# A change to a kernel

A Trainium2 kernel in raw Bass for eight cores. Each change is traced through the code before it is run; then its result is given, and at the end why.

## The inputs

From the reference program:

~~~python
D_MODEL = 1024
BATCH = 8
SEQ = 2048
DEPTH = 2
N_A_LAYERS = DEPTH // 2
N_B_LAYERS = DEPTH - N_A_LAYERS
HEAD_DIM = 64
RWKV_HEADS = D_MODEL // HEAD_DIM
DECAY_LORA = 64
AAA_LORA = 64
GATE_LORA = 160
ATTN_HEADS = D_MODEL // HEAD_DIM
KV_HEADS = 4
GROUP = ATTN_HEADS // KV_HEADS
WINDOW = 128
BLOCK = 128
D_FF = 2816
CONV_WIDTH = 3
RMS_EPS = 1e-6
GN_EPS = 64e-5
NEG_INF = -1e30
def setup_inputs(seed: int = 0) -> dict:
    key = jax.random.key(seed)
    ks = jax.random.split(key, 27)
    nrm = lambda k, shape, scale: jax.random.normal(k, shape, jnp.float32) * scale
    D, NA, NB = D_MODEL, N_A_LAYERS, N_B_LAYERS
    return {
        'x': nrm(ks[0], (BATCH, SEQ, D), 1.0),
        'norm_g': 1.0 + nrm(ks[1], (DEPTH, 4, D), 0.05),
        'mu': jax.random.uniform(ks[2], (NA, 6, D), jnp.float32),
        'w_rkv': nrm(ks[3], (NA, 3, D, D), D ** -0.5),
        'w_decay0': jax.random.uniform(ks[4], (NA, D), jnp.float32, -6.5, -1.5),
        'w_decay1': nrm(ks[5], (NA, D, DECAY_LORA), D ** -0.5),
        'w_decay2': nrm(ks[6], (NA, DECAY_LORA, D), 0.1 * DECAY_LORA ** -0.5),
        'a0': nrm(ks[7], (NA, D), 0.1),
        'a1': nrm(ks[8], (NA, D, AAA_LORA), D ** -0.5),
        'a2': nrm(ks[9], (NA, AAA_LORA, D), 0.5 * AAA_LORA ** -0.5),
        'g1': nrm(ks[10], (NA, D, GATE_LORA), D ** -0.5),
        'g2': nrm(ks[11], (NA, GATE_LORA, D), GATE_LORA ** -0.5),
        'k_k': 0.85 + nrm(ks[12], (NA, D), 0.05),
        'k_a': 1.0 + nrm(ks[13], (NA, D), 0.05),
        'r_k': nrm(ks[14], (NA, RWKV_HEADS, HEAD_DIM), 0.1),
        'gn_g': 1.0 + nrm(ks[15], (NA, D), 0.05),
        'gn_b': nrm(ks[16], (NA, D), 0.01),
        'w_o_rwkv': nrm(ks[17], (NA, D, D), D ** -0.5),
        'kv_g': 1.0 + nrm(ks[18], (D,), 0.05),
        'w_kv': nrm(ks[19], (D, 2 * KV_HEADS * HEAD_DIM), D ** -0.5),
        'w_q': nrm(ks[20], (NB, D, ATTN_HEADS * HEAD_DIM), D ** -0.5),
        'sinks': nrm(ks[21], (NB, ATTN_HEADS), 0.5),
        'w_o_attn': nrm(ks[22], (NB, ATTN_HEADS * HEAD_DIM, D), (ATTN_HEADS * HEAD_DIM) ** -0.5),
        'w_up': nrm(ks[23], (DEPTH, D, 2 * D_FF), D ** -0.5),
        'conv_w': nrm(ks[24], (DEPTH, CONV_WIDTH, 2 * D_FF), CONV_WIDTH ** -0.5),
        'conv_b': nrm(ks[25], (DEPTH, 2 * D_FF), 0.01),
        'w_down': nrm(ks[26], (DEPTH, D_FF, D), D_FF ** -0.5),
    }
~~~

## The kernel

This version passes the check below. Parts that the changes do not touch are left out, as marked.

~~~python
import numpy as np
import concourse.bass as bass
import concourse.mybir as mybir
from contextlib import ExitStack
from concourse.bass_utils import run_bass_kernel_spmd
F32 = mybir.dt.float32
BF16 = mybir.dt.bfloat16
AF = mybir.ActivationFunctionType
ALU = mybir.AluOpType
AX = mybir.AxisListType
T, D, DFF = 2048, 1024, 2816
NCST = 1352
# ... lines 13 to 856 left out
def tail(k):
# ... lines 858 to 943 left out
    def pe(e, w):
        def pre_stat(l, tg):
            w.wait_ge(a_fln, 4 * l + tg - 1)
            if l == 0 and tg == 2:
                w.wait_ge(a_zl, 4)
            if l == 1:
                w.wait_ge(a_pln, 3 if tg < 2 else 4)
                w.wait_ge(a_wo, 24 if tg < 2 else 32)
            for c in range(8):
                w.wait_ge(a_fsq, squared(l, tg) + c + 1)
                ins = e.matmul(k.bank(6 + tg % 2), k.onesb, sqs(l, tg, c), start=c == 0, stop=c == 7)
            ins.then_inc(p_fss, 1)
# ... lines 956 to 997 left out
        def down_stat(l, hf, oc, lo=0, hi=2):
# ... lines 999 to 1056 left out
                w.wait_ge(a_vv, min(2 * p + 6, 8))
                if p >= 2:
                    w.wait_ge(a_qq, 12)
                    w.wait_ge(a_pln, p)
            elif oc == 1:
                w.wait_ge(v_qq, min(5 * (p + 2) + 1, 20))
                w.wait_ge(a_wo, 8 * p)
            else:
                w.wait_ge(a_wo, 8 * p + oc - 1)
            for kk in range(8):
                ins = e.matmul(k.bank(6 + oc % 2), wo[:, kk, oc * 128:(oc + 1) * 128], oT[:, kk, :], start=kk == 0, stop=kk == 7)
            ins.then_inc(p_wo, 1)
        def post_stat(p):
            w.wait_ge(a_wo, 8 * p + 7)
            for c in range(8):
                w.wait_ge(g_osq, 8 * p + c + 1)
                ins = e.matmul(k.bank(6), k.onesb, sq[c], start=c == 0, stop=c == 7)
            ins.then_inc(p_post, 1)
        def scores(i):
            b, u, tg = i // 4, i % 4, i // 16
            w.wait_ge(a_P, i - 1)
            w.wait_ge(v_kk, 2 * tg + 2)
            w.wait_ge(a_qq, 3 * tg + 3)
            w.wait_ge(v_qq, 5 * tg + 5)
            w.wait_ge(g_ini, 1)
            w.wait_ge(v_ini, 3)
            banks = [S[i % 2][:, x * 512:(x + 1) * 512].rearrange("p (h s) -> p h s", h=2) for x in range(2)]
            for x in range(2):
                e.matmul(banks[x], k.identb, (amask0 if b == 0 else amask).unsqueeze(1).to_broadcast([128, 2, 256]), start=True, stop=False)
                e.matmul(banks[x][:, :, 0:1], k.onesb, skz[:, 4 * u + x:4 * u + x + 3:2].unsqueeze(2), start=False, stop=False)
            for j in range(2):
                for x in range(2):
                    sl = slice(x * 64, x * 64 + 64)
                    ins = e.matmul(banks[x][:, j, 1:256], qT[tg % 2][sl, 2 * u + j, (b % 4) * 128:(b % 4 + 1) * 128],
                                   kT[sl, u // 2, b * 128 + 1:(b + 2) * 128], start=False, stop=j == 1)
            ins.then_inc(p_sc, 1)
        def turn_p(i):
            w.wait_ge(a_P, i + 1)
            w.wait_ge(v_PT, i)
            for hh in range(4):
                for j in range(2):
                    ins = e.transpose(k.bankb(BPT, (hh * 2 + j) * 128, (hh * 2 + j + 1) * 128), Pb[i % 2][:, hh, j * 128:(j + 1) * 128], k.identb)
            ins.then_inc(p_PT, 1)
        def weighted(i):
            b, u = i // 4, i % 4
            w.wait_ge(v_PT, i + 1)
            w.wait_ge(v_o, i)
            w.wait_ge(a_oT, i // 4)
            w.wait_ge(a_vv, min(2 * (b // 4) + 2, 8))
            w.wait_ge(g_vz, 2 * (b // 4) + 2)
            for hh in range(4):
                x, j = hh // 2, hh % 2
                kv = (u // 2) * 2 + x
                out = k.bank(BO, (2 * j + x) * 65, (2 * j + x + 1) * 65)
                e.matmul(out, PT[i % 2][:, hh, 0, :], vz[:, (b - 1) % 10, kv, :], start=True, stop=False)
                ins = e.matmul(out, PT[i % 2][:, hh, 1, :], vt[:, b % 10, kv, :], start=False, stop=True)
            ins.then_inc(p_o, 1)
        def turn_o(b):
            w.wait_ge(v_o, 4 * b + 4)
            for c in range(8):
                ins = e.transpose(k.bankb(BO, c * 128, (c + 1) * 128), otok[b % 2][:, c * 128:(c + 1) * 128], k.identb)
            ins.then_inc(p_oT, 1)
        def z_out(q):
            tg, oc = q // 8, q % 8
            w.wait_ge(d_wo, 16)
            if q >= 4:
                w.wait_ge(v_zc if q % 2 == 0 else a_zc, q // 2 - 1)
            for kk in range(8):
                ins = e.matmul(k.bank(q % 4), wz[:, kk, oc * 128:(oc + 1) * 128], zT[:, kk, tg * 512:(tg + 1) * 512],
                               start=kk == 0, stop=kk == 7)
            ins.then_inc(p_zo, 1)
        def z_stat(q):
            tg, oc = q // 8, q % 8
            w.wait_ge(a_zl, tg - 1)
            if tg == 3:
                w.wait_ge(a_fln, 1)
            w.wait_ge(a_zq, q + 1)
            e.matmul(k.bank(zbank(tg)), k.onesb, zsq[q % 2], start=oc == 0, stop=oc == 7).then_inc(p_zs, 1)
        def layer(l):
            for hf in range(2):
# ... lines 1137 to 1143 stand in the diff
                    if 0 < oc < 7 or oc == 7 and hf == 0: down_stat(l, hf, oc - 1)
                    if l == 0 and hf == 1 and oc == 5: att_stat(0)
        for q in range(32):
            z_out(q)
            if q >= 3: z_stat(q - 3)
            if q == 23: pre_stat(0, 0)
        z_stat(29)
        z_stat(30)
        pre_stat(0, 1)
        z_stat(31)
        layer(0)
        att_keys(0, 0)
        down_stat(0, 1, 7, 1, 2)
        att_keys(0, 1)
        for j in range(2):
            att_values(0, j)
        for c in range(8):
            att_queries(0, c)
        att_stat(1)
        for s in range(NB + 3):
            t, l = s // 16, s % 16
            if s < NB: scores(s)
            if s % 4 == 2 and s >= 6: turn_o((s - 6) // 4)
            if 1 <= s <= NB: turn_p(s - 1)
            if 2 <= s <= NB + 1: weighted(s - 2)
            if t < 3:
                if l == (2 if t == 0 else 0):
                    att_keys(t + 1, 0)
                    att_keys(t + 1, 1)
                if l == (3 if t == 0 else 1):
                    att_values(t + 1, 0)
                    att_values(t + 1, 1)
                    att_queries(t + 1, 0)
            if 1 <= t <= 3 and 2 <= l <= 5:
                out_proj(t - 1, 2 * l - 4)
                out_proj(t - 1, 2 * l - 3)
            if 1 <= t <= 3 and l == 7: post_stat(t - 1)
            if t < 3 and 7 <= l <= 13: att_queries(t + 1, l - 6)
            if t < 2 and l == 14: att_stat(t + 2)
            if s == NB - 7: pre_stat(1, 0)
            if s == NB: pre_stat(1, 1)
        for oc in range(8):
            out_proj(3, oc)
        layer(1)
        down_stat(1, 1, 7, 1, 2)
    def act(e, w):
        def pre_square(l, tg, c):
            if l == 0:
                w.wait_ge(v_zx, 8 * tg + c + 1)
                if tg >= 2:
                    w.wait_ge(p_zo, 32)
            else:
                w.wait_ge(v_xx, 8 * tg + 8)
                w.wait_ge(p_vv, 8)
                w.wait_ge(p_qq, 32)
                if tg >= 2:
                    w.wait_ge(p_wo, 32)
            e.activation(sqs(l, tg, c), X(tg, c), AF.Square).then_inc(a_fsq, 1)
        def pre_rstd(l, tg):
            w.wait_ge(p_fss, 4 * l + tg + 1)
            if l == 0:
                w.wait_ge(g_zn, 32 if tg >= 2 else 0)
                w.wait_ge(v_fh, 8 * (tg - 1))
            else:
                w.wait_ge(v_hh, 32)
                w.wait_ge(v_fh, 32 + 8 * min(tg, 2))
            e.activation(rr(l, tg), k.bank(6 + tg % 2), AF.Ln, bias=k.eps_rms, scale=1.0 / D).then_inc(a_fln, 1)
            w.wait_ge(a_fln, 4 * l + tg + 1)
            e.activation(rr(l, tg), rr(l, tg), AF.Exp, scale=-0.5).then_inc(a_frs, 1)
        def bias(l, hf, n):
            H = 2 * l + hf
            N, ch = 44 * H + n, chan(n)
            w.wait_ge(g_G, 22 * H + n // 2 - 1)
            if l == 0 and hf == 0:
                w.wait_ge(v_zx, 16)
            w.wait_ge(p_up, N + 1)
            e.activation(cv[n % 4], pair(hf, n), AF.Identity, bias=cb(l, ch), scale=cw(l, 2, ch)).then_inc(a_cv, 1)
        def gelu(l, hf, n):
            H = 2 * l + hf
            w.wait_ge(v_cv, 44 * H + n + 1)
# ... lines 1224 to 1226 left out
            w.wait_ge(v_do, q + 1)
            w.wait_ge(p_ds, q - 3)
            e.activation(osq[q % 4], O(hf, oc, g), AF.Square).then_inc(a_dq, 1)
        def down_rstd(l, hf, g):
            H = 2 * l + hf
            w.wait_ge(p_ds, 16 * H + 15 + g)
            w.wait_ge(v_fh, 32 * l + 32)
            w.wait_ge(g_dm, 16 * H)
            e.activation(r[g], k.bank(6 + g), AF.Ln, bias=k.eps_rms, scale=1.0 / D).then_inc(a_dl, 1)
            w.wait_ge(a_dl, 2 * H + g + 1)
            e.activation(r[g], r[g], AF.Exp, scale=-0.5).then_inc(a_dr, 1)
        def att_norm(n):
            w.wait_ge(p_pre, n + 1)
            w.wait_ge(v_hh, 8 * n)
            w.wait_ge(a_stg, 24)
            e.activation(rs, k.bank(bk6(n)), AF.Ln, bias=k.eps_rms, scale=1.0 / D).then_inc(a_ln, 1)
            w.wait_ge(a_ln, n + 1)
            e.activation(rs, rs, AF.Exp, scale=-0.5).then_inc(a_rs, 1)
        def post_norm(p):
            w.wait_ge(p_post, p + 1)
            w.wait_ge(g_or, 8 * p)
            e.activation(pr, k.bank(6), AF.Ln, bias=k.eps_rms, scale=1.0 / D).then_inc(a_pln, 1)
            w.wait_ge(a_pln, p + 1)
            e.activation(pr, pr, AF.Exp, scale=-0.5).then_inc(a_pr, 1)
        def att_values(n, j):
            b = (4 * n + 2 * j) % 10
            w.wait_ge(p_vv, 2 * n + j + 1)
            w.wait_ge(p_o, 16 * n + 8 * j - 32)
            w.wait_ge(g_vz, 2 * n + j - 4)
            e.activation(vt[:, b:b + 2, :, 0:64], k.bank(bk6(n) + 1 - j).rearrange("p (b h f) -> p b h f", b=2, h=4), AF.Copy).then_inc(a_vv, 1)
        def att_queries(n, c):
            w.wait_ge(p_qq, 8 * n + c + 1)
            w.wait_ge(p_sc, 16 * n - 16)
            if n == 1 and c >= 4:
                w.wait_ge(g_dm, 32)
            e.activation(qT[n % 2][:, c, :], k.bank(bk6(n)), AF.Copy, scale=0.125).then_inc(a_qq, 1)
        def softmax(i):
            w.wait_ge(v_mx, i + 1)
            w.wait_ge(p_PT, i - 1)
            for hh in range(4):
                ins = e.activation(Pb[i % 2][:, hh, :], S[i % 2][:, hh * 256:(hh + 1) * 256], AF.Exp, bias=nm[i % 4][:, hh:hh + 1])
            ins.then_inc(a_P, 1)
        def out_copy(p, oc):
            w.wait_ge(p_wo, 8 * p + oc + 1)
            w.wait_ge(v_xx, 8 * p)
            w.wait_ge(v_dx, 32)
            e.activation(o[:, oc, :], k.bank(6 + oc % 2), AF.Copy).then_inc(a_wo, 1)
        def turn_o(b):
            w.wait_ge(p_oT, b + 1)
            w.wait_ge(p_wo, 8 * (b // 4))
            e.activation(oT[:, :, (b % 4) * 128:(b % 4 + 1) * 128], k.bankb(BO).rearrange("p (c t) -> p c t", c=8), AF.Copy).then_inc(a_oT, 1)
        def stage(i):
            w.wait_ge(d_stg[i % 2], 16 * (i // 2 + 1))
            if i < 16:
                w.wait_ge(v_dx, 16)
                out, gain = wq[:, i // 2, (i % 2) * 512:(i % 2 + 1) * 512], k.pcol(4, i // 2)
            else:
                w.wait_ge(g_G, 44)
                out, gain = wkv[:, i - 16, :], k.pcol(21, i - 16)
            e.activation(out, stg[i % 2], AF.Copy, scale=gain).then_inc(a_stg, 1)
        def z_copy(q):
            w.wait_ge(p_zo, q + 1)
            if q >= 24:
                w.wait_ge(v_zx, q - 23)
            e.activation(yo[q // 8][q % 8], k.bank(q % 4), AF.Copy).then_inc(a_zc, 1)
        def z_square(q):
            if q % 2 == 0:
                w.wait_ge(v_zc, q // 2 + 1)
            else:
                w.wait_ge(a_zc, q // 2 + 1)
            w.wait_ge(p_zs, q - 1)
            e.activation(zsq[q % 2], yo[q // 8][q % 8], AF.Square).then_inc(a_zq, 1)
        def z_rstd(tg):
            w.wait_ge(p_zs, 8 * tg + 8)
            w.wait_ge(g_zn, 8 * tg)
            e.activation(zr, k.bank(zbank(tg)), AF.Ln, bias=k.eps_rms, scale=1.0 / D).then_inc(a_zl, 1)
            w.wait_ge(a_zl, tg + 1)
            e.activation(zr, zr, AF.Exp, scale=-0.5).then_inc(a_zr, 1)
        def layer(l):
            for hf in range(2):
# ... lines 1307 to 1315 stand in the diff
                    if l == 0 and hf == 1 and 26 <= n < 42: stage(n - 26)
                    if n % 2 == 1: gelu(l, hf, n - 1)
                for oc in range(8):
                    if l == 0 and hf == 1 and oc < 4:
                        stage(16 + 2 * oc)
                        stage(17 + 2 * oc)
                    for g in range(2):
                        down_square(l, hf, oc, g)
                    if l == 0 and hf == 1 and oc == 5: att_norm(0)
            down_rstd(l, 1, 0)
            down_rstd(l, 1, 1)
        for q in range(32):
            if q % 2 == 1: z_copy(q)
            z_square(q)
            if q in (10, 18, 26): z_rstd(q // 8 - 1)
            if 13 <= q < 21: pre_square(0, 0, q - 13)
            if q == 25: pre_rstd(0, 0)
            if q >= 24: pre_square(0, 1, q - 24)
        pre_rstd(0, 1)
        layer(0)
        for j in range(2):
            att_values(0, j)
        for c in (2, 4, 6):
            att_queries(0, c)
        att_norm(1)
        for s in range(NB + 3):
            t, l = s // 16, s % 16
            if s % 4 == 2 and s >= 6: turn_o((s - 6) // 4)
            if s < NB: softmax(s)
            if 1 <= t <= 3 and 2 <= l <= 5:
                out_copy(t - 1, 2 * l - 4)
                out_copy(t - 1, 2 * l - 3)
            if t < 3:
                if l == (3 if t == 0 else 1):
                    att_values(t + 1, 0)
                    att_values(t + 1, 1)
                if l in (8, 10, 12): att_queries(t + 1, l - 6)
            if 1 <= t <= 3 and l == 7: post_norm(t - 1)
            if t < 2 and l == 14: att_norm(t + 2)
            if t == 3: pre_square(1, l // 8, l % 8)
            if s == NB - 6: pre_rstd(1, 0)
            if s == NB + 1: pre_rstd(1, 1)
        for oc in range(8):
            out_copy(3, oc)
        layer(1)
    def dve(e, w):
        def scaled(l, tg, c):
            w.wait_ge(a_frs, 4 * l + tg + 1)
            if l == 1:
                w.wait_ge(p_qq, 32)
                if tg >= 2:
                    w.wait_ge(p_wo, 32)
            elif tg >= 2:
                w.wait_ge(p_zo, 32)
            e.scalar_tensor_tensor(hF[tg // 2][:, c, (tg % 2) * 512:(tg % 2 + 1) * 512], X(tg, c), k.pcol(4 * l + 2, c), rr(l, tg),
                                   ALU.mult, ALU.mult).then_inc(v_fh, 1)
        def conv(l, hf, n):
            H = 2 * l + hf
            N, ch, C, ps = 44 * H + n, chan(n), cv[n % 4], pair(hf, n)
            w.wait_ge(a_cv, N + 1)
            e.scalar_tensor_tensor(C[:, 1:1024], ps[:, 0:1023], cw(l, 1, ch), C[:, 1:1024], ALU.mult, ALU.add).then_inc(v_c1, 1)
            w.wait_ge(v_c1, N + 1)
            e.scalar_tensor_tensor(C[:, 2:1024], ps[:, 0:1022], cw(l, 0, ch), C[:, 2:1024], ALU.mult, ALU.add)
            if hf == 0:
                e.tensor_copy(halo[:, ch, :], ps[:, 1022:1024]).then_inc(v_cv, 1)
            else:
                w.wait_ge(v_hc, 4 * l + 4)
                e.tensor_tensor(C[:, 0:2], C[:, 0:2], hc[:, ch, :], ALU.add).then_inc(v_cv, 1)
        def halo_parts(l):
            w.wait_ge(v_cv, 44 * 2 * l + 44)
            e.tensor_tensor(hc[:, :, 0], halo[:, :, 0], cwa(l, 0), ALU.mult).then_inc(v_hc, 1)
            e.tensor_tensor(hx, halo[:, :, 1], cwa(l, 1), ALU.mult).then_inc(v_hc, 1)
            e.tensor_tensor(hc[:, :, 1], halo[:, :, 1], cwa(l, 0), ALU.mult).then_inc(v_hc, 1)
            w.wait_ge(v_hc, 4 * l + 3)
            e.tensor_tensor(hc[:, :, 0], hc[:, :, 0], hx, ALU.add).then_inc(v_hc, 1)
        def down_copy(l, hf, oc, g):
            H = 2 * l + hf
            if hf == 1 and oc == 7 and g == 0:
                w.wait_ge(p_d7, l + 1)
            else:
                w.wait_ge(p_dn, 8 * H + oc + 1)
            e.tensor_copy(O(hf, oc, g), down_bank(hf, oc, g)).then_inc(v_do, 1)
        def update(l, hf, g, oc):
            x = X(2 * hf + g, oc)
            w.wait_ge(g_dm, 16 * (2 * l + hf) + (5 if l == 1 and hf == 1 else 8) * g + oc + 1)
            e.scalar_tensor_tensor(x, O(hf, oc, g), k.pcol(4 * l + 3, oc), x, ALU.mult, ALU.add).then_inc(v_dx, 1)
        def att_scaled(n, lo=0, hi=8):
            w.wait_ge(a_rs, n + 1)
            w.wait_ge(p_qq, 8 * n)
            for c in range(lo, hi):
                e.tensor_tensor(hA[:, c, :], X(n, c), rs, ALU.mult).then_inc(v_hh, 1)
        def att_keys(n, g):
            w.wait_ge(p_kk, 2 * n + g + 1)
            e.tensor_copy(kT[:, g, 128 + n * 512:128 + (n + 1) * 512], k.bank(bk6(n) + 1 - g)).then_inc(v_kk, 1)
        def att_queries(n, c):
            w.wait_ge(p_qq, 8 * n + c + 1)
            w.wait_ge(p_sc, 16 * n - 16)
            if n == 1 and c >= 4:
                w.wait_ge(g_dm, 32)
            e.tensor_scalar(qT[n % 2][:, c, :], k.bank(bk6(n) + 1), 0.125, None, ALU.mult).then_inc(v_qq, 1)
        def maximum(i):
            w.wait_ge(p_sc, i + 1)
            w.wait_ge(a_P, i - 3)
            e.tensor_reduce(nm[i % 4], S[i % 2].rearrange("p (h s) -> p h s", h=4), AX.X, ALU.max, negate=True).then_inc(v_mx, 1)
        def turn_p(i):
            w.wait_ge(p_PT, i + 1)
            w.wait_ge(p_o, i - 1)
            e.tensor_copy(PT[i % 2].rearrange("p h j q -> p (h j q)"), k.bankb(BPT)).then_inc(v_PT, 1)
        def weighted(i):
            b, u = i // 4, i % 4
            O = k.bank(BO, 0, 260).rearrange("p (j x f) -> p j x f", j=2, x=2)
            w.wait_ge(p_o, i + 1)
            w.wait_ge(v_o, i - 3)
            e.reciprocal(rd[i % 4].rearrange("p (j x) -> p j x", j=2), O[:, :, :, 64]).then_inc(v_rd, 1)
            w.wait_ge(v_rd, i + 1)
            w.wait_ge(p_oT, b - 1)
            e.tensor_tensor(otok[b % 2][:, u * 256:(u + 1) * 256].rearrange("p (j x f) -> p j x f", j=2, x=2),
                            O[:, :, :, 0:64],
                            rd[i % 4].rearrange("p (j x) -> p j x", j=2).unsqueeze(3).to_broadcast([128, 2, 2, 64]),
                            ALU.mult).then_inc(v_o, 1)
        def att_update(p, oc):
            w.wait_ge(g_or, 8 * p + oc + 1)
            e.scalar_tensor_tensor(X(p, oc), o[:, oc, :], k.pcol(5, oc), X(p, oc), ALU.mult, ALU.add).then_inc(v_xx, 1)
        def z_copy(q):
            w.wait_ge(p_zo, q + 1)
            if q >= 24:
                w.wait_ge(v_zx, q - 23)
            e.tensor_copy(yo[q // 8][q % 8], k.bank(q % 4)).then_inc(v_zc, 1)
        def z_update(tg, oc):
            w.wait_ge(d_x[tg], 32)
            w.wait_ge(g_zn, 8 * tg + oc + 1)
            e.scalar_tensor_tensor(X(tg, oc), yo[tg][oc], k.pcol(1, oc), X(tg, oc), ALU.mult, ALU.add).then_inc(v_zx, 1)
        def last(g, oc):
            w.wait_ge(a_dr, 6 + g + 1)
            e.scalar_tensor_tensor(O(1, oc, g), O(1, oc, g), k.pcol(7, oc), r[g], ALU.mult, ALU.mult).then_inc(v_lo, 1)
            w.wait_ge(v_lo, 3 * g + oc - 4)
            e.tensor_tensor(X(2 + g, oc), X(2 + g, oc), O(1, oc, g), ALU.add).then_inc(v_ly, 1)
        def layer(l):
# ... lines 1454 to 1463 stand in the diff
                    for g in range(2):
                        w.wait_ge(v_dx, 16 * (2 * l + hf))
                        down_copy(l, hf, oc, g)
                    if l == 0 and hf == 1 and oc == 5: att_scaled(0)
        for q in range(32):
            if q % 2 == 0: z_copy(q)
            if 12 <= q < 20: z_update(0, q - 12)
            if 22 <= q < 30: z_update(1, q - 22)
            if q >= 26: scaled(0, 0, q - 26)
        for c in range(6, 8):
            scaled(0, 0, c)
        for c in range(8):
            scaled(0, 1, c)
        z_update(2, 0)
        layer(0)
        e.tensor_copy(skb, sinks)
        e.memset(skz, 0.0).then_inc(v_ini, 1)
        w.wait_ge(v_ini, 1)
        e.tensor_tensor(skf, sinks, skb, ALU.subtract)
        e.tensor_copy(skz[0:1, :], skb[0:1, :]).then_inc(v_ini, 1)
        w.wait_ge(v_ini, 2)
        e.tensor_copy(skz[32:33, :], skf[32:33, :]).then_inc(v_ini, 1)
        for g in range(2):
            att_keys(0, g)
        for i, c in enumerate((0, 1, 3, 5, 7)):
            att_queries(0, c)
            if i > 0:
                update(0, 1, 0, 2 * i - 2)
                update(0, 1, 0, 2 * i - 1)
        for s in range(NB + 3):
            t, l = s // 16, s % 16
            if s < NB: maximum(s)
            if 1 <= s <= NB: turn_p(s - 1)
            if 2 <= s <= NB + 1: weighted(s - 2)
            if s < 2: att_scaled(1, 4 * s, 4 * s + 4)
            if 2 <= s < 10: update(0, 1, 1, s - 2)
            if t < 3:
                if l == (2 if t == 0 else 0):
                    att_keys(t + 1, 0)
                    att_keys(t + 1, 1)
                if l == (3 if t == 0 else 1): att_queries(t + 1, 0)
                if l in (7, 9, 11, 13): att_queries(t + 1, l - 6)
            if 1 <= t <= 3 and 8 <= l <= 15: att_update(t - 1, l - 8)
            if t < 2 and l == 15: att_scaled(t + 2)
            if t == 3 and 11 <= l <= 14:
                scaled(1, 0, 2 * l - 22)
                scaled(1, 0, 2 * l - 21)
        for c in range(8):
            scaled(1, 1, c)
        layer(1)
        for g in range(2):
            last(g, 5)
            update(1, 1, g, 0)
            last(g, 6)
            for oc in range(1, 3):
                update(1, 1, g, oc)
            last(g, 7)
            for oc in range(3, 5):
                update(1, 1, g, oc)
        w.wait_ge(v_dx, 58)
        w.wait_ge(v_ly, 6)
    def pool(e, w):
        def up_load(l, hf, n):
            H = 2 * l + hf
            if n >= 42:
                w.wait_ge(p_up, 44 * H + n - 2)
            elif n >= 6:
                w.wait_ge(p_up, 44 * H + n - 5)
            elif hf == 1:
                w.wait_ge(p_dn, 8 * H if n >= 3 else 8 * H - 1)
            elif l == 0:
                w.wait_ge(v_zx, 17 if n == 5 else 0)
            else:
                if n < 4:
                    w.wait_ge(p_sc, 48)
                else:
                    w.wait_ge(p_post, 4)
            e.dma_start(out=wup[slot(n)], in_=d["w_up"][l, chan(n), :, :, :]).then_inc(d_wup[slot(n)], 16)
        def down_load(l, hf, oc):
            H = 2 * l + hf
            if oc == 0:
                w.wait_ge(p_up, 44 * H + 39)
            elif oc == 1:
                w.wait_ge(p_up, 44 * H + 44)
            else:
                w.wait_ge(p_dn, 8 * H + oc - 1)
            e.dma_start(out=wdn[oc % 2], in_=d["w_down"][l, oc, :, :, :]).then_inc(d_wdn[oc % 2], 16)
        def gated(l, hf, i):
            H = 2 * l + hf
            w.wait_ge(a_ge, 22 * H + i + 1)
            w.wait_ge(v_cv, 44 * H + 2 * i + 2)
            w.wait_ge(p_dn, 8 * H)
            if l == 0 and hf == 0:
                w.wait_ge(p_zo, 32)
                w.wait_ge(v_zx, 24 if i >= 16 else 0)
            if l == 1 and hf == 0:
                w.wait_ge(p_wo, 32)
                if i >= 19:
                    w.wait_ge(p_post, 4)
                    w.wait_ge(g_or, 32)
            b = 2 * (i % 2)
            e.tensor_tensor(G[:, i, :], cv[b], cv[b + 1], ALU.mult).then_inc(g_G, 1)
        def normed(l, hf, g, oc):
            w.wait_ge(a_dr, 2 * (2 * l + hf) + g + 1)
            e.tensor_tensor(O(hf, oc, g), O(hf, oc, g), r[g], ALU.mult).then_inc(g_dm, 1)
        def att_squares(n):
            w.wait_ge(p_pre, n)
            w.wait_ge(p_post, n - 2)
            w.wait_ge(v_dx, 8 * n + 8)
            if n == 0:
                w.wait_ge(g_G, 44)
            else:
                w.wait_ge(p_dn, 16)
                w.wait_ge(a_stg, 24)
            for c in range(8):
                e.tensor_tensor(hA[:, c, :] if n == 0 else sq[c], X(n, c), X(n, c), ALU.mult).then_inc(g_sq, 1)
        def att_values(n, j):
            b = (4 * n + 2 * j) % 10
            w.wait_ge(a_vv, 2 * n + j + 1)
            w.wait_ge(p_o, 16 * n + 8 * j - 28)
            e.tensor_scalar(vz[:, b:b + 2, :, 0:64], vt[:, b:b + 2, :, 0:64], no_first, None, ALU.mult).then_inc(g_vz, 1)
        def out_square(p, oc):
            w.wait_ge(a_wo, 8 * p + oc + 1)
            w.wait_ge(p_pre, min(p + 3, 4))
            w.wait_ge(p_post, p)
            e.tensor_tensor(sq[oc], o[:, oc, :], o[:, oc, :], ALU.mult).then_inc(g_osq, 1)
        def out_norm(p, oc):
            w.wait_ge(a_pr, p + 1)
            w.wait_ge(g_osq, 8 * p + 8)
            e.tensor_tensor(o[:, oc, :], o[:, oc, :], pr, ALU.mult).then_inc(g_or, 1)
        def z_norm(tg, oc):
            w.wait_ge(a_zr, tg + 1)
            e.tensor_tensor(yo[tg][oc], yo[tg][oc], zr, ALU.mult).then_inc(g_zn, 1)
        def layer(l):
# ... lines 1598 to 1605 stand in the diff
                    if n == 40: down_load(l, hf, 0)
                    if n == 43: down_load(l, hf, 1)
                    if n % 2 == 1: gated(l, hf, n // 2)
                    if hf == 1 and 4 <= n < 20: normed(l, 0, (n - 4) // 8, (n - 4) % 8)
                for oc in range(2, 8):
                    down_load(l, hf, oc)
                    if l == 0 and hf == 1 and oc == 5: att_squares(0)
                if hf == 0:
                    for n in range(5):
                        up_load(l, 1, n)
        for n in range(5):
            up_load(0, 0, n)
        for tg in range(2):
            for oc in range(8):
                z_norm(tg, oc)
        w.wait_ge(v_fh, 16)
        z_norm(2, 0)
        layer(0)
        w.wait_ge(p_dn, 16)
        e.memset(kT[:, :, 0:128], 0.0)
        e.memset(vz[:, 9, :, 0:64], 0.0)
        e.memset(vt[:, :, :, 64:65], 1.0)
        e.memset(vz[:, :, :, 64:65], 1.0).then_inc(g_ini, 1)
        att_squares(1)
        for oc in range(8):
            normed(0, 1, 0, oc)
        for j in range(2):
            att_values(0, j)
        for oc in range(8):
            normed(0, 1, 1, oc)
        for s in range(NB + 3):
            t, l = s // 16, s % 16
            if s == 8:
                w.wait_ge(v_dx, 24)
                e.dma_start(out=wo, in_=d["w_o_attn"][:, :, :]).then_inc(d_woa, 16)
            if t < 3 and l == (3 if t == 0 else 1):
                att_values(t + 1, 0)
                att_values(t + 1, 1)
            if 1 <= t <= 3 and 2 <= l <= 5:
                out_square(t - 1, 2 * l - 4)
                out_square(t - 1, 2 * l - 3)
            if 1 <= t <= 3 and l == 8:
                for oc in range(8):
                    out_norm(t - 1, oc)
            if t < 2 and l == 9: att_squares(t + 2)
            if t == 3 and l == 1:
                for n in range(4):
                    up_load(1, 0, n)
        for oc in range(8):
            out_square(3, oc)
        up_load(1, 0, 4)
        layer(1)
        for g in range(2):
            for oc in range(5):
                normed(1, 1, g, oc)
        w.wait_ge(g_dm, 58)
    def sp(e, w):
        load_x(k, e, w, d_x, lambda tg: None)
        w.wait_ge(v_zx, 24)
        for i in range(24):
            w.wait_ge(a_stg, i - 1)
            src = d["w_q"][:, i // 2, (i % 2) * 512:(i % 2 + 1) * 512] if i < 16 else d["w_kv"][:, i - 16, :]
            e.dma_start(out=stg[i % 2], in_=src).then_inc(d_stg[i % 2], 16)
        for hf in range(2):
            for g in range(2):
                tg = 2 * hf + g
                for oc in ((0, 1, 2, 3, 4, 5, 6, 7) if hf == 0 else (5, 0, 6, 1, 2, 7, 3, 4)):
                    if hf == 1 and oc >= 5:
                        w.wait_ge(v_ly, 3 * g + oc - 4)
                    else:
                        w.wait_ge(v_dx, 32 + 16 * hf + (5 if hf else 8) * g + oc + 1)
                    e.dma_start(out=d["y"][oc * 128:(oc + 1) * 128, tg * 512:(tg + 1) * 512], in_=X(tg, oc)).then_inc(d_y, 16)
        w.wait_ge(d_y, 16 * 32)
    k.run(pe=pe, act=act, dve=dve, pool=pool, sp=sp)
def build():
    nc = bass.Bass("TRN2", target_bir_lowering=False)
    dram = {}
    def din(name, shape):
        dram[name] = nc.dram_tensor(name, list(shape), F32, kind="ExternalInput").ap()
    din("x", [4, 128, 8, 512]); din("cst", [128, NCST]); din("par", [128, NPAR]);
# ... lines 1686 to 1694 left out
        before = list(k.sems)
# ... lines 1696 to 1773 left out
~~~

## The check

Each version is built for the chip and then run in the instruction-level simulator with its race detector on. The run must end, and the outputs must be finite and agree with the reference within bounds. A version can fail by a data race, a semaphore race, a deadlock, NaN or inf, wrong values, a read of memory that it has not written, or a refusal by the build. The simulator fills memory that was never written with NaN and refuses most reads of bytes that still belong to an earlier tile. The race detector takes semaphore waits and drains, with what follows from them, as order. Queue order serves between TensorE's matmuls and transposes, except in the row-tile case below; on another engine it does not order a compute instruction's write after an earlier compute instruction's read, whatever the distance. It also counts as data races, when nothing orders them, two engines on one PSUM bank and 32-partition quadrant, reads included; two matmuls from different row tiles of one tiling mode into one bank and quadrant; and two Pool instructions in which different Q7 cores both read or both write the same 16 partitions, the cores being counted from each operand's start partition. A wait on an engine's compute instruction covers its earlier compute instructions. Most reads of SBUF or PSUM bytes last written under another tensor's name are refused, padding included.

## Change 1, to the kernel above

~~~diff
--- before.py
+++ after.py
@@ -1137,7 +1137,7 @@
                 for n in range(44):
                     up(l, hf, n)
                     if l == 1 and hf == 0 and n == 0: post_stat(3)
-                    if hf == 0 and n in (18, 26): pre_stat(l, 2 + (n - 18) // 8)
+                    if hf == 0 and n in (22, 30): pre_stat(l, 2 + (n - 22) // 8)
                     if hf == 1 and n == 0: down_stat(l, 0, 7)
                 for oc in range(8):
                     down(l, hf, oc)
@@ -1307,9 +1307,9 @@
                 for n in range(44):
                     bias(l, hf, n)
                     if l == 1 and hf == 0 and n == 0: post_norm(3)
-                    if l == 0 and hf == 0 and n == 7: z_rstd(3)
-                    if hf == 0 and 10 <= n < 26: pre_square(l, 2 + (n - 10) // 8, (n - 10) % 8)
-                    if hf == 0 and n in (19, 27): pre_rstd(l, 2 + (n - 19) // 8)
+                    if l == 0 and hf == 0 and n == 11: z_rstd(3)
+                    if hf == 0 and 14 <= n < 30: pre_square(l, 2 + (n - 14) // 8, (n - 14) % 8)
+                    if hf == 0 and n in (23, 31): pre_rstd(l, 2 + (n - 23) // 8)
                     if hf == 1 and n == 0:
                         down_rstd(l, 0, 0)
                         down_rstd(l, 0, 1)
@@ -1454,10 +1454,12 @@
             for hf in range(2):
                 for n in range(44):
                     conv(l, hf, n)
-                    if l == 0 and hf == 0 and 1 <= n < 16: z_update(2 + n // 8, n % 8)
+                    if l == 0 and hf == 0 and 1 <= n < 24 and n % 3 > 0:
+                        i = 2 * (n // 3) + n % 3
+                        if i < 16: z_update(2 + i // 8, i % 8)
                     if l == 1 and hf == 0 and 2 <= n < 10: att_update(3, n - 2)
-                    if hf == 0 and 21 <= n < 29: scaled(l, 2, n - 21)
-                    if hf == 0 and 29 <= n < 37: scaled(l, 3, n - 29)
+                    if hf == 0 and 25 <= n < 33: scaled(l, 2, n - 25)
+                    if hf == 0 and 33 <= n < 41: scaled(l, 3, n - 33)
                     if hf == 1 and 8 <= n < 24: update(l, 0, (n - 8) // 8, (n - 8) % 8)
                 if hf == 0: halo_parts(l)
                 for oc in range(8):
@@ -1598,8 +1600,9 @@
             for hf in range(2):
                 for n in range(44):
                     if n + 5 < 44: up_load(l, hf, n + 5)
-                    if l == 0 and hf == 0 and n < 7: z_norm(2, n + 1)
-                    if l == 0 and hf == 0 and 7 <= n < 15: z_norm(3, n - 7)
+                    if l == 0 and hf == 0 and n < 23 and n % 3 < 2:
+                        i = 2 * (n // 3) + n % 3 + 1
+                        if i < 16: z_norm(2 + i // 8, i % 8)
                     if l == 1 and hf == 0 and n < 2:
                         for oc in range(4):
                             out_norm(3, 4 * n + oc)
~~~

### Trace

1. The diff, hunk by hunk.
 - PE `layer`: `pre_stat(l, 2)` and `pre_stat(l, 3)` move from after `up` 18 and 26 to after 22 and 30 (banks 6 and 7, `p_fss`).
 - ACT `layer`: `z_rstd(3)` moves from n=7 to 11 (`zr`, `a_zl`, `a_zr`). `pre_square` moves from n=10..25 to 14..29 (`sqs`, `a_fsq`). `pre_rstd` moves from 19, 27 to 23, 31 (`rr`, `a_fln`, `a_frs`).
 - DVE `layer`: the layer 0 `z_update` calls are thinned to n%3>0 (X, `yo`, `v_zx`). `scaled` moves from 21..36 to 25..40 (`hF[1]`, `v_fh`).
 - Pool `layer`: `z_norm` is thinned to n%3<2 (`yo`, `zr`, `g_zn`).
 No buffer, shape or instruction form is new.

2. Does the new index on DVE cover every item once, in order? `i = 2 * (n // 3) + n % 3` with n%3 of 1 or 2: n=1→1, 2→2, 4→3, 5→4, 10→7, 11→8, 20→14, 22→15, 23→16, the last excluded by `if i < 16`. Items 1..15 appear once each, and item 0 is `z_update(2, 0)` before `layer(0)`. `v_zx` therefore still reaches 32, and `2 + i // 8, i % 8` gives (2,1)..(2,7), (3,0)..(3,7).

3. The same for Pool: `i = 2 * (n // 3) + n % 3 + 1` with n%3 of 0 or 1: n=0→1, 1→2, 3→3, 4→4, 9→7, 10→8, 19→14, 21→15, 22→16 excluded. Items 1..15 once each; item 0 is the earlier `z_norm(2, 0)`. `g_zn` ends at 32 as before.

4. `z_rstd(3)` overwrites `zr`. It waits `g_zn` >= 24, which is `z_norm(2, 7)` at Pool n=9, and `p_zs` >= 32, which `z_stat(31)` gives before PE enters `layer(0)`. `z_norm(3, 0)` waits `a_zr` >= 4. So every old reader of `zr` precedes the write, and the new readers follow the Exp.

5. Can this exchange deadlock now that Pool asks at n=10 while ACT answers at n=11? Pool at n=10 is past `gated(4)`, so `g_G` is 5; `bias(11)` needs `g_G` >= 11//2-1 = 4. `bias(11)` also needs `p_up` >= 12. Load 11 was issued at Pool n=6, and `up_load(15)` precedes the blocked `z_norm`. On DVE, conv 8, 9 and 10 come before the first blocked item, `z_update(3, 0)` at n=11, and conv 11 precedes that too. `z_update(2, 7)` at n=10 needs only `g_zn` 24 from Pool n=9. `gated(4)` needs `gelu(8)`, which ACT issues at n=9. The body of `up` is left out, so its bank waits are not visible; waits on convs up to 10 would be met. The chain opens.

6. The general pairing: `z_update` item i at DVE n needs `z_norm` item i at Pool n-1 (1/0, 2/1, 4/3, 11/10, 22/21). Pool enters trip n-1 after `gated` of pairs complete by n-2, which needs at most `v_cv` n-1, i.e. conv n-2. DVE has then passed that conv. The `up_load` of Pool trip n-1 is number n+4 and needs `p_up` >= n-1, i.e. up n-2. None of these waits points forward.

7. Squares. `pre_square(0, 2, c)` at ACT n=14+c waits `v_zx` 17+c; the last is 24, DVE n=10. `pre_square(0, 3, c)` at n=22+c waits 25+c: c=0 is met at DVE n=11, c=7 (ACT n=29) at DVE n=22. Each DVE trip is earlier than the ACT trip that needs it, so ACT does not hold up the convs that DVE must run.

8. PE stalls. `pre_stat(0, 2)` follows up 22 and needs all tg=2 squares, the last at ACT n=21. `bias(21)` needs up 21, already issued. It also waits `a_zl` 4 (ACT n=11) and `a_fln` 1, which frees bank 6. `pre_stat(0, 3)` follows up 30, with squares ending at ACT n=29 and `bias(29)` needing up 29. Neither blocks its own supplier, and `start=c == 0` still opens each statistics group.

9. `pre_rstd(0, 2)` at ACT n=23 waits `p_fss` 3, `v_fh` 8 and `g_zn` 32. `z_norm(3, 7)` is at Pool n=21, before `gated(10)`, after `gated(9)`. `gated(9)` needs `gelu(18)`, from ACT n=19, and conv 19. DVE at trip 19 or earlier waits at most for `z_update` item 13, supplied at Pool n=18. The wait is met. For tg=3 at n=31: `p_fss` 4 comes after up 30, and `v_fh` 16 was met before the layer.

10. `scaled(0, 2, c)` at DVE n=25..32 waits `a_frs` 3, from ACT n=23; tg=3 at 33..40 waits `a_frs` 4, from ACT n=31. Is `sqs` overwritten early? The definition of `sqs` is left out. If the squares share `hF[1]`, the tg=3 squares (22..29) and tg=2 scalings (25..32) keep the same offsets as before the shift, and `a_frs` follows `p_fss`. All the scalings precede conv 41, so a later chain through `v_cv` of 42 or more covers them, and `down_rstd` additionally waits `v_fh` 32*l+32.

11. Who may overwrite `yo[3]`, now read until DVE n=22 rather than 15? `z_copy` with `w.wait_ge(v_zx, q - 23)` suggests that it shares bytes with `yo[0]`. Allocation lines are left out. The visible reuse waits are `v_zx` 16 in `bias`, 17 in `up_load(5)`, and 24 in `gated` and `sp`. These are satisfied by tg 0..2 and never asked tg=3 to finish, so they admit a write while tg=3 is still live; the thresholds themselves carry the same dependencies after the spread. Anything behind the first `p_dn` increment needs `g_G` 22, hence conv 43, hence the end of `z_update`. Only an unseen reuse ordered merely by loop position between trips 16 and 22 would be exposed, and no printed line shows one.

12. `sp` starts the staging DMA at `v_zx` 24, now DVE n=10. That count still implies `g_zn` 24, `a_zr` 3 and `p_zs` 24. `gated` at i=16, n=33, needs the same count and is later still.

13. Layer 1. `pre_square(1, 3, c)` needs `v_xx` 32, from `att_update(3)` at DVE n=2..9, before ACT n=22. `pre_rstd(1, 2)` and `(1, 3)` need `v_fh` 48, given by `scaled(1, 0)` and `scaled(1, 1)` before the layer. `pre_stat` needs `a_pln` 4 and `a_wo` 32, both from n=0 or earlier. `a_fln` 5 and 6 come from the attention loop. `pre_stat` after up 22 and 30 again has its squares by ACT 21 and 29.

14. Semaphore races: `v_zx`, `g_zn`, `a_zl`, `a_fsq`, `p_fss` and `v_fh` each keep a single incrementing engine and their former increment order, so every threshold names the same instruction as before.

15. Weighing: coverage is exact, the producer trips precede the consumer trips, and every moved read keeps its explicit wait. The riskiest access is the rewrite of `zr` at ACT n=11 against Pool's spread reads; `w.wait_ge(g_zn, 8 * tg)` with 24 closes it. The remainder is an unseen buffer reuse around `yo` or `sqs`. The forecast is that the version passes.

Verdict before the run: it passes the check (chance of passing: 91 in 100).

### Result

The version passed the check.

## Why change 1 passed

A near version deadlocked:

~~~text
DeadlockException: Deadlock detected!
simulate(): machine quiescent with 5 timeline(s) still parked — deadlock:
  Core 0: ACT waits for PL, PL waits for ACT.
  Core 0: ACT is stuck at I-33475 (EventSemaphore, just before kernel.py:1210): g_zn (Sem112) is 31 and must be >= 32. PL I-37168 (TensorTensor, kernel.py:1598) would add 1, but comes 7 instructions after I-37161, where PL is stuck.
  Core 0: PL is stuck at I-37161 (EventSemaphore, just before kernel.py:1567): a_ge (Sem132) is 9 and must be >= 10. ACT I-33481 (Activation, kernel.py:1224) would add 1, but comes 6 instructions after I-33475, where ACT is stuck; 78 more instructions would add to it.
[cut]
~~~

From that version to this one:

~~~diff
--- before.py
+++ after.py
@@ -1138,5 +1138,5 @@
                     up(l, hf, n)
                     if l == 1 and hf == 0 and n == 0: post_stat(3)
-                    if hf == 0 and n in (18, 26): pre_stat(l, 2 + (n - 18) // 8)
+                    if hf == 0 and n in (22, 30): pre_stat(l, 2 + (n - 22) // 8)
                     if hf == 1 and n == 0: down_stat(l, 0, 7)
                 for oc in range(8):
@@ -1309,6 +1309,6 @@
                     if l == 1 and hf == 0 and n == 0: post_norm(3)
                     if l == 0 and hf == 0 and n == 11: z_rstd(3)
-                    if hf == 0 and 10 <= n < 26: pre_square(l, 2 + (n - 10) // 8, (n - 10) % 8)
-                    if hf == 0 and n in (19, 27): pre_rstd(l, 2 + (n - 19) // 8)
+                    if hf == 0 and 14 <= n < 30: pre_square(l, 2 + (n - 14) // 8, (n - 14) % 8)
+                    if hf == 0 and n in (23, 31): pre_rstd(l, 2 + (n - 23) // 8)
                     if hf == 1 and n == 0:
                         down_rstd(l, 0, 0)
@@ -1459,6 +1459,6 @@
                         if i < 16: z_update(2 + i // 8, i % 8)
                     if l == 1 and hf == 0 and 2 <= n < 10: att_update(3, n - 2)
-                    if hf == 0 and 21 <= n < 29: scaled(l, 2, n - 21)
-                    if hf == 0 and 29 <= n < 37: scaled(l, 3, n - 29)
+                    if hf == 0 and 25 <= n < 33: scaled(l, 2, n - 25)
+                    if hf == 0 and 33 <= n < 41: scaled(l, 3, n - 33)
                     if hf == 1 and 8 <= n < 24: update(l, 0, (n - 8) // 8, (n - 8) % 8)
                 if hf == 0: halo_parts(l)
~~~

The deciding place is `pre_rstd(0, 2)` on ACT, whose `w.wait_ge(g_zn, 32 if tg >= 2 else 0)` needs all 16 layer 0 `z_norm` items of tg 2 and 3. Spreading them puts the last, `z_norm(3, 7)` (item 15), at Pool trip 21.

In the near version that call stood at ACT trip 19 (`n in (19, 27)`), ahead of `if n % 2 == 1: gelu(l, hf, n - 1)` in the same trip. Pool at trip 19 had issued item 14, so `g_zn` was 16 + 15 = 31, as the message says. It then stopped in `gated(9)` at `w.wait_ge(a_ge, 22 * H + i + 1)`, needing 10 with 9 given. The tenth is `gelu(18)`, queued behind the stuck ACT wait. Each engine waited for the other, and every engine parked.

Here `if hf == 0 and n in (23, 31)` moves the call to trip 23. `gelu(18)` is issued at ACT trip 19 and lets Pool pass `gated(9)`. Item 15 at trip 21 precedes `gated(10)`, so it needs no later gelu. The rule comes from the code and the message: each engine runs its queue in order, so a wait must not need an increment that depends on work behind it.

The trace in hindsight. Step 9 decided it: it placed `z_norm(3, 7)` at Pool trip 21, "before `gated(10)`, after `gated(9)`", and traced that to `gelu(18)` at ACT trip 19. The near version's message names that very chain. One clause is false, without harm to the forecast: step 15's "the producer trips precede the consumer trips" does not hold for `a_zr`, since `z_norm(3, 0)` at Pool trip 10 waits for `z_rstd(3)` at ACT trip 11, as step 5 says and shows to be safe.

Step 6 lists only `v_cv` and `p_up` for Pool and omits `a_ge`, the half of the cycle that mattered; step 9 supplies it. Step 15 names the `zr` rewrite as riskiest, whereas the near version broke at the `g_zn` 32 wait.

Steps 5, 10 and 11 rest in part on left-out lines (`up`, `sqs`, the `yo` allocation). The pass settles, for the simulator, that no unseen wait or reuse breaks the order; the chip was not run.

To carry over. When a producer's items are spread over more loop trips, find the trip of the last one and check that every wait for the full count stands after the work that lets the producer reach it, including increments queued later in the waiting engine's own trip.
